# A change to a kernel

A Trainium2 kernel in raw Bass. Each change is traced through the code before it is run; then its result is given, and at the end why.

## The inputs

From the reference program:

~~~python
D_MODEL = 1024
BATCH = 1
SEQ = 512
DEPTH = 1
DEC_BATCH = 8
DEC_SEQ = 1
PAST_LEN = 4096
PAGE_SIZE = 128
N_META = 16
POOL_WIDTH = D_MODEL // 2
POOL_WINDOWS = (2, 4, 8, 16)
N_POOL_GROUPS = len(POOL_WINDOWS)
POOL_GROUP = POOL_WIDTH // N_POOL_GROUPS
POOL_STATE = max(POOL_WINDOWS) - 1
HEAD_DIM = 64
N_HEADS = (D_MODEL // 2) // HEAD_DIM
N_KV_HEADS = 2
GQA_GROUP = N_HEADS // N_KV_HEADS
ATTN_WIDTH = N_HEADS * HEAD_DIM
KV_WIDTH = N_KV_HEADS * HEAD_DIM
MIX_WIDTH = POOL_WIDTH + ATTN_WIDTH
IN_WIDTH = POOL_WIDTH + ATTN_WIDTH + 2 * KV_WIDTH
WINDOW = 128
BLOCK = 128
ROPE_DIM = HEAD_DIM // 4
ROPE_THETA = 500000.0
D_FF = ((8 * D_MODEL // 3 + 127) // 128) * 128
EPS = 1e-6
SCALE = HEAD_DIM ** -0.5
NEG_INF = -1e30
kernel_name = 'hymba_pool_swa_sink_macaron_step'
_drawn_inputs = setup_inputs
def setup_inputs(seed: int = 0) -> dict:
    key = jax.random.key(seed)
    ks = jax.random.split(key, 24)
    nrm = lambda k, shape, scale: scale * jax.random.normal(k, shape, jnp.float32)
    gain = lambda k, shape: 1.0 + 0.05 * jax.random.normal(k, shape, jnp.float32)
    n_win = min(WINDOW, PAST_LEN)
    return {
        'x_prompt': nrm(ks[0], (BATCH, SEQ, D_MODEL), 1.0),
        'x_sample': nrm(ks[1], (DEC_BATCH, DEC_SEQ, D_MODEL), 1.0),
        'state_pool': nrm(ks[2], (DEPTH, DEC_BATCH, POOL_STATE, POOL_WIDTH), 1.0),
        'cache_k': nrm(ks[3], (DEPTH, DEC_BATCH, n_win, N_KV_HEADS, HEAD_DIM), 1.0),
        'cache_v': nrm(ks[4], (DEPTH, DEC_BATCH, n_win, N_KV_HEADS, HEAD_DIM), 1.0),
        'meta_tokens': nrm(ks[5], (N_META, D_MODEL), 1.0),
        'ffn1_norm': gain(ks[6], (DEPTH, D_MODEL)),
        'ffn1_w_gate': nrm(ks[7], (DEPTH, D_MODEL, D_FF), D_MODEL ** -0.5),
        'ffn1_w_up': nrm(ks[8], (DEPTH, D_MODEL, D_FF), D_MODEL ** -0.5),
        'ffn1_w_down': nrm(ks[9], (DEPTH, D_FF, D_MODEL), D_FF ** -0.5),
        'mix_norm': gain(ks[10], (DEPTH, D_MODEL)),
        'w_in': nrm(ks[11], (DEPTH, D_MODEL, IN_WIDTH), D_MODEL ** -0.5),
        'q_norm': gain(ks[12], (DEPTH, HEAD_DIM)),
        'k_norm': gain(ks[13], (DEPTH, HEAD_DIM)),
        'attn_sinks': nrm(ks[14], (DEPTH, N_HEADS), 1.0),
        'pool_w': nrm(ks[15], (DEPTH, N_POOL_GROUPS, POOL_GROUP, POOL_GROUP), POOL_GROUP ** -0.5),
        'pool_scale': gain(ks[16], (DEPTH, POOL_WIDTH)),
        'w_out': nrm(ks[17], (DEPTH, MIX_WIDTH, D_MODEL), MIX_WIDTH ** -0.5),
        'ffn2_norm': gain(ks[18], (DEPTH, D_MODEL)),
        'ffn2_w_gate': nrm(ks[19], (DEPTH, D_MODEL, D_FF), D_MODEL ** -0.5),
        'ffn2_w_up': nrm(ks[20], (DEPTH, D_MODEL, D_FF), D_MODEL ** -0.5),
        'ffn2_w_down': nrm(ks[21], (DEPTH, D_FF, D_MODEL), D_FF ** -0.5),
    }
def setup_inputs(seed=0):
    import zlib
    import numpy as np
    out = dict(_drawn_inputs(seed))
    spreads = {}
    factors = {'q_norm': 8.0, 'attn_sinks': 8.0, 'ffn2_norm': 3.401}
    for name, (base, spread) in spreads.items():
        noise = np.random.default_rng([zlib.crc32(name.encode()), seed]).standard_normal(out[name].shape)
        drawn = base * np.exp(spread * noise) if base else spread * noise
        out[name] = __import__('jax').numpy.asarray(drawn.astype(out[name].dtype))
    for name, factor in factors.items():
        out[name] = (out[name] * factor).astype(out[name].dtype)
    return out
~~~

## The kernel

This version passes the check below. Parts that the changes do not touch are left out, as marked.

~~~python
import math
from contextlib import ExitStack
import numpy as np
import concourse.bass as bass
from concourse import mybir
ALU = mybir.AluOpType
ACT = mybir.ActivationFunctionType
F32 = mybir.dt.float32
F32R = mybir.dt.float32r
BF16 = mybir.dt.bfloat16
AX = mybir.AxisListType.X
P = 128
D = 1024
KD = D // P
F = 2816
KF = F // P
META, SEQ, NDEC = 16, 512, 8
TP = META + SEQ
NT = TP + NDEC
NH_ALL = NT // 2
NOUT = SEQ + NDEC
NH_OUT = NOUT // 2
HD = 64
HEADS, KVH = 8, 2
GQ = HEADS // KVH
WIN = 128
POOLW = 512
# ... lines 28 to 33 stand in the diff
PAST = 4096
ROPE = HD // 4
# ... lines 36 to 42 stand in the diff
DOWN_T = KF // 2
# ... lines 44 to 52 left out
MIX = ["k", "v", "q0", "q1", "q2", "q3", "u0", "u1", "u2", "u3"]
# ... lines 54 to 61 stand in the diff
        q = U_IN <= u < U_OUT and MIX[u - U_IN][0] == "q"
        total[u % RAW] += OUT_LOADS if U_OUT <= u < U_A2 else KVH if q else 1
# ... lines 64 to 68 left out
def build(nc, a):
# ... lines 70 to 75 left out
    def place(name, shape, dt=F32, offset=None):
        size = int(np.prod(shape[1:])) * (2 if dt == BF16 else 4)
        size = (size + 31) // 32 * 32
        o = at[0] if offset is None else offset
        if offset is None:
            at[0] += size
            assert at[0] <= ARENA, (name, at[0])
        return nc.alloc_sbuf_tensor_at(name, list(shape), dt, offset=base + o), o + size
    xT, _ = place("xT", [P, KD, NT])
    xhi_at = at[0]
    xhi, _ = place("xhi", [P, KD, NT], F32R)
    xlo, _ = place("xlo", [P, KD, NT], F32R)
    h_at = at[0]
    hhi, _ = place("hhi", [P, KF, NT], F32R)
    hlo, _ = place("hlo", [P, KF, NT], F32R)
    h_end = at[0]
    raw, _ = place("raw", [P, RAW, DOWN_T, P])
# ... lines 93 to 107 stand in the diff
    eps, _ = place("eps", [P, 1])
    dsum, _ = place("dsum", [P, NDEC])
    small, _ = place("small", [P, 2, 32])
    gains, _ = place("gains", [P, N_GAIN])
    sink, _ = place("sink", [P, HEADS])
    nsink, _ = place("nsink", [P, HEADS])
    ssink, _ = place("ssink", [HD, 2])
    o = h_at
# ... lines 116 to 122 stand in the diff
    o = h_at
    cosT, o = place("cosT", [P, NT], offset=o)
# ... lines 125 to 127 left out
    ckT, _ = place("ckT", [P, NDEC, P], offset=ck_at)
# ... lines 129 to 131 left out
    qT, o = place("qT", [P, GQ, NOUT], offset=o)
    kT, o = place("kT", [P, PAD + NT], offset=o)
    vT, o = place("vT", [P, PAD + NT], offset=o)
    tok, o = place("tok", [P, 2 * 512], offset=o)
    stT, o = place("stT", [P, NG, NDEC, STATE + 1], offset=o)
    mhi, o = place("mhi", [P, KD, NOUT], F32R, offset=o)
    mlo, o = place("mlo", [P, KD, NOUT], F32R, offset=o)
# ... lines 139 to 149 stand in the diff
    prob, _ = place("prob", [P, 2, GQ, 2 * P], offset=prob_at)
# ... lines 151 to 154 left out
    ps = ctx.enter_context(nc.psum_tensor("ps", [P, 8, 512], F32))
    pair = [ps[:, 0:2, :], ps[:, 2:4, :]]
    nsum = ps[:, 4:6, :]
    turn = ps[:, 6:8, :]
    scorebank = [ps[:, 2:4, :], ps[:, 4:6, :]]
    def sem(name):
        return ctx.enter_context(nc.semaphore(name))
    x_loaded = [sem(f"x_loaded{c}") for c in range(5)]
    consts_loaded = sem("consts_loaded")
# ... lines 164 to 166 left out
    wlo_ready = sem("wlo_ready")
# ... lines 168 to 178 stand in the diff
    sqsum_ready = sem("sqsum_ready")
    sqsum_zero = sem("sqsum_zero")
# ... lines 181 to 186 stand in the diff
    hlo_ready = sem("hlo_ready")
    zg_ready = sem("zg_ready")
# ... lines 189 to 191 left out
    rot_ready = sem("rot_ready")
    qk_ready = sem("qk_ready")
    pads_zero = sem("pads_zero")
    tok_ready = sem("tok_ready")
# ... lines 196 to 222 left out
    E_MIX = E_B1 + KD
# ... lines 224 to 228 left out
    E_USE = {u: E_MIX + i for i, u in enumerate(PAIR_USES)}
    before = {}
    for i, u in enumerate(PAIR_USES):
        prev = [v for v in PAIR_USES[:i] if pair_of[v] == pair_of[u]]
        before[u] = E_USE[prev[-1]] + 1 if prev else E_MIX - 1 + pair_of[u]
    filled = {u: i + 1 for i, u in enumerate(extra)}
    summed_at = {0: 1, 1: 3, 2: 6, 3: 10}
    def up_to(const, slope=0, it=None):
# ... lines 237 to 242 stand in the diff
        if it is None:
            return t[:, d, c0:c0 + w]
        return t[:, :, :].rearrange("p k n -> p (k n)")[:, bass.ds((it * step + d) * NT + c0, w)]
    def gain(g, d, it):
# ... lines 247 to 252 stand in the diff
        first = P - META
        sp.dma_start(xtok[0:META, 0, :], a["meta"]).then_inc(x_loaded[0], 16)
        sp.dma_start(xtok[META:P, 0, :], a["xp"][0:first, :]).then_inc(x_loaded[0], 16)
# ... lines 256 to 263 left out
        def load(c, src, it=None):
# ... lines 265 to 311 left out
        for dst, src in ((cosT[:], a["cos"]), (sinT[:], a["sin"]),
                         (ck[0:WIN - 1], a["ck"][:, 1:WIN, :].rearrange("b t c -> t b c")),
                         (cv[0:WIN - 1], a["cv"][:, 1:WIN, :].rearrange("b t c -> t b c")),
                         (state[0:NDEC * STATE], a["state"].rearrange("b t c -> (b t) c")),
                         (poolw[:], a["pool_w"].rearrange("g c e -> c g e"))):
            sp.dma_start(dst, src).then_inc(mixin_loaded, 16)
        for dst, src in ((a["o_ks"][:, 0:WIN - 1, :], a["ck"][:, 1:WIN, :]),
                         (a["o_vs"][:, 0:WIN - 1, :], a["cv"][:, 1:WIN, :]),
                         (a["o_ps"][:, 0:STATE - 1, :], a["state"][:, 1:STATE, :])):
# ... lines 321 to 352 left out
    def _(pe):
        def product(c, it, slope, dst, tiles, hi, lo, k0, kall, c0, n, wait_k=None, ks=None):
            if ks is None or ks[0] == 0:
                pe.wait_ge(wlo_ready, up_to(c + 1, slope, it))
            for kk in ks or range(tiles):
# ... lines 358 to 360 left out
                for w, x in ((whi, hi), (whi, lo), (wlo, hi)):
                    for s in range(2):
                        last = nc.tensor.matmul(
                            dst[:, s, 0:n], w[:, c % 2, kk, :], x[:, k, c0 + s * n:c0 + (s + 1) * n],
# ... lines 365 to 373 stand in the diff
            if c >= 2:
                pe.wait_ge(evacuated, c - 1)
            dst = pair[(c + 1) % 2].rearrange("p s n -> p (s n)")
            for k in range(KD):
# ... lines 378 to 396 stand in the diff
                if ks is None or ks[0] == 0:
                    pe.wait_ge(evacuated, up_to(ea + 2 * f + j - 1, 2, it))
                product(ua + 2 * f + j, it, 2, pair[j], KD, xhi, xlo, 0, KD, c0, n, wait_k, ks)
            def x_there(k):
                pe.wait_ge(xlo_ready, s["x0"] + k + 1)
            gate_or_up(0, None, [0, 1, 2, 3, 4, 5], wait_k=x_there)
# ... lines 403 to 408 stand in the diff
            gate_or_up(1, None, f=KF - 1)
# ... lines 410 to 442 left out
        def project(m, ks=None, wait_k=None):
            name = MIX[m]
            if ks is None or ks[0] == 0:
                pe.wait_ge(evacuated, before[name])
# ... lines 447 to 479 stand in the diff
        for b in range(NBLK):
            nc.tensor.transpose(flat[:, b * P:(b + 1) * P], vT[:, b * P:(b + 1) * P], ident[:, :])
# ... lines 482 to 497 stand in the diff
            return pair[pair_of[name]]
# ... lines 499 to 521 left out
        def scores(i):
# ... lines 523 to 530 stand in the diff
            for j in range(GQ):
# ... lines 532 to 576 left out
        def decode_attend():
# ... lines 578 to 580 left out
            for g in range(KVH):
                rows = slice(g * HD, (g + 1) * HD)
                for b in range(NDEC):
                    c = (g * NDEC + b) * GQ
                    last = nc.tensor.matmul(dst[rows, g, b * GQ:(b + 1) * GQ], cv[:, b, rows],
# ... lines 586 to 592 stand in the diff
        pool_map(0)
# ... lines 594 to 623 left out
        for d in range(KD):
# ... lines 625 to 630 left out
            def mixed_there(k):
                if d == 0 and k == NG:
                    pe.wait_ge(olo_ready, 2 * QT)
            product(U_OUT + d, None, 0, pair[d % 2], KD, mhi, mlo, 0, KD, 0, NH_OUT, mixed_there)
# ... lines 635 to 648 stand in the diff
            if c >= 2:
                act.wait_ge(unit_done, up_to(c - 1, slope, it))
            nc.scalar.copy(whi[:, c % 2, 0:t, :], raw[:, c % RAW, 0:t, :]).then_inc(whi_ready, 1)
# ... lines 652 to 661 stand in the diff
            if c:
# ... lines 663 to 678 stand in the diff
            def step_a(f, it=None):
                split_hi(ua + 2 * f + 2, it)
                act.wait_ge(evacuated, up_to(ea + 2 * f + 1, 4, it))
                nc.scalar.activation(act_gate[:, cols], gate[:, cols], ACT.Silu).then_inc(silu_ready, 1)
# ... lines 683 to 718 left out
                    step_b(1, it)
# ... lines 720 to 726 stand in the diff
            c0, n = (0, NH_ALL) if x == 0 else (META, NH_OUT)
            act.wait_ge(evacuated, E_USE[MIX[x + (x > 0)]] + 1)
            if x >= 2:
                act.wait_ge(rot_filled, x - 1)
# ... lines 731 to 744 stand in the diff
                act.wait_ge(probs_turned, i - 1)
# ... lines 746 to 752 stand in the diff
            act.wait_ge(probs_turned, i + 1)
            if i >= 1:
                act.wait_ge(attended, i)
            nc.scalar.copy(probT[:, 0, :], turn[:, 0, :]).then_inc(probT_a, 1)
# ... lines 757 to 762 left out
        def pool_hi(g):
            act.wait_ge(pair_filled, filled[f"P{g}"])
            nc.scalar.activation(halves(mhi[:, g, :], NH_OUT), pair[0][:, :, 0:NH_OUT], ACT.Copy,
                                 scale=gains[:, G_POOL + g:G_POOL + g + 1]).then_inc(phi_ready, 1)
# ... lines 767 to 786 stand in the diff
# ... lines 787 to 791 left out
# ... lines 792 to 798 stand in the diff
# ... lines 799 to 805 left out
        for i in range(3, 2 * QT):
# ... lines 807 to 813 left out
            if i == 5:
                act.wait_ge(pair_filled, filled["so"])
                for g in range(KVH):
                    rows = slice(g * HD, (g + 1) * HD)
                    last = nc.scalar.copy(mhi[rows, NG:NG + GQ, SEQ:NOUT],
                                          pair[0][rows, g, 0:NDEC * GQ].rearrange("p (b j) -> p j b", b=NDEC))
                last.then_inc(dohi_ready, 1)
        for d in range(KD):
# ... lines 822 to 828 stand in the diff
            act.wait_ge(y_sent[r], 32 * (KD // 2))
    @block.vector
    def _(dve):
        steps = [0]
        def chain(ins):
# ... lines 834 to 852 stand in the diff
            nc.vector.tensor_tensor(wlo[:, c % 2, 0:t, :], raw[:, c % RAW, 0:t, :],
                                    whi[:, c % 2, 0:t, :].bitcast(F32), ALU.subtract).then_inc(wlo_ready, 1)
        def x_lo(d, g, c0, n, base, it=None):
            dve.wait_ge(xhi_ready, up_to(base + d + 1, 2, it))
# ... lines 857 to 879 stand in the diff
# ... lines 880 to 926 left out
# ... lines 927 to 934 stand in the diff
            dve.wait_ge(unit_done, U_IN + m + 1)
            nc.vector.tensor_tensor(halves(dst, n), pair[pair_of[MIX[m]]][:, :, 0:n],
                                    halves(rstd[:, c0:c0 + 2 * n], n), ALU.mult).then_inc(evacuated, 1)
        def take_z(x):
            c0, n = (0, NH_ALL) if x == 0 else (META, NH_OUT)
            dve.wait_ge(zg_ready, x) if x else None
            scaled(x + (x > 0), gate[:, c0:c0 + 2 * n], c0, n)
        def rotate(x):
# ... lines 943 to 957 stand in the diff
# ... lines 958 to 980 left out
        def maxima(i):
            s = i % 2
            g = i % 2
# ... lines 984 to 990 stand in the diff
# ... lines 991 to 1012 left out
# ... lines 1013 to 1030 stand in the diff
        rotate(2)
# ... lines 1032 to 1038 left out
        nc.vector.tensor_copy(ckT[:, :, 0:WIN - 1],
                              pair[1].rearrange("p s n -> p (s n)").rearrange("p (b k) -> p b k", b=NDEC)[
# ... lines 1041 to 1046 stand in the diff
                              ).then_inc(evacuated, 1)
        dve.wait_ge(evacuated, E_USE["st"] + 1)
# ... lines 1049 to 1065 left out
        maxima(2)
# ... lines 1067 to 1073 stand in the diff
        pool_mean(2)
        dve.wait_ge(dexp_ready, 1)
        nc.vector.tensor_tensor(dsmall[:, 5:6], dsmall[:, 3:4], dsmall[:, 4:5], ALU.add).then_inc(evacuated, 1)
        dve.wait_ge(evacuated, E_USE["sr"] + 1)
# ... lines 1078 to 1092 left out
        for i in range(3, 2 * QT):
# ... lines 1094 to 1104 left out
            if i == 5:
# ... lines 1106 to 1112 left out
                last.then_inc(evacuated, 1)
        for d in range(KD):
            dve.wait_ge(unit_done, U_OUT + d + 1)
            x_d = halves(xT[:, d, META:NT], NH_OUT)
# ... lines 1117 to 1124 stand in the diff
    def _(pool):
        def square(d, e0, c0, n, done, it=None):
            pool.wait_ge(evacuated, up_to(e0 + d + 1, 1, it))
            x_d = tile(xT, d, it, c0, 2 * n, 1)
            nc.gpsimd.tensor_tensor(sq[:, c0:c0 + 2 * n], x_d, x_d, ALU.mult).then_inc(sq_ready, 1)
            pool.wait_ge(sq_ready, up_to(done + d + 1, 1, it))
# ... lines 1131 to 1136 stand in the diff
            square(0, E_B1, 0, NH_ALL, 0, it)
        pool.wait_ge(unit_done, U_IN)
        nc.gpsimd.memset(kT[:, 0:PAD], 0.0).then_inc(pads_zero, 1)
# ... lines 1140 to 1142 left out
        pool.wait_ge(nsum_filled, 2)
        nc.gpsimd.memset(sqsum[:, :], 0.0).then_inc(sqsum_zero, 1)
        pool.wait_ge(mixin_loaded, 16 * 6)
# ... lines 1146 to 1158 stand in the diff
            pool.wait_ge(evacuated, E_USE[f"u{g}"] + 1)
            if g:
                pool.wait_ge(pooled, g)
            src = up[:, g % 2, :]
            for s in range(g + 1):
# ... lines 1164 to 1168 left out
                src = dst
        pool.wait_ge(sqsum_zero, 2)
        with pool.Fori(0, KD) as it:
            square(0, E_OUT, META, NH_OUT, KD, it)
# ... lines 1173 to 1179 stand in the diff
        for i in range(half):
# ... lines 1181 to 1183 left out
    masks = [np.where(m, 0.0, NEG).astype(np.float32) for m in (band & (j >= PAD), band)]
# ... lines 1185 to 1187 left out
    cos, sin = np.ones((P, NT), np.float32), np.zeros((P, NT), np.float32)
    for h in range(0, P, HD):
# ... lines 1190 to 1196 stand in the diff
# ... lines 1197 to 1224 left out
~~~

## The check

Each version is built for the chip and then run in the instruction-level simulator with its race detector on. The run must end, and the outputs must be finite and agree with the reference within bounds. A version can fail by a data race, a semaphore race, a deadlock, NaN or inf, wrong values, a read of memory that it has not written, or a refusal by the build. The simulator fills memory that was never written with NaN and refuses most reads of bytes that still belong to an earlier tile. The race detector takes semaphore waits and drains, with what follows from them, as order. Queue order serves between TensorE's matmuls and transposes, except in the row-tile case below; on another engine it does not order a compute instruction's write after an earlier compute instruction's read, whatever the distance. It also counts as data races, when nothing orders them, two engines on one PSUM bank and 32-partition quadrant, reads included; two matmuls from different row tiles of one tiling mode into one bank and quadrant; and two Pool instructions in which different Q7 cores both read or both write the same 16 partitions, the cores being counted from each operand's start partition. A wait on an engine's compute instruction covers its earlier compute instructions. Most reads of SBUF or PSUM bytes last written under another tensor's name are refused, padding included.

## Change 1, to the kernel above

~~~diff
--- before.py
+++ after.py
@@ -28,6 +28,7 @@
 NG = 4
 WINDOWS = (2, 4, 8, 16)
 STATE = 15
+BLKS = 6
 PAD = (-META) % P
 NBLK = (PAD + TP) // P
 QT = SEQ // P
@@ -36,7 +37,7 @@
 EPS = 1e-6
 SCALE = HD ** -0.5
 NEG = -1e30
-N_CONST = 13
+N_CONST = 9
 G_POOL, G_Q, G_K = 3 * KD, 3 * KD + NG, 3 * KD + NG + 1
 N_GAIN = G_K + 1
 RAW = 4
@@ -54,8 +55,7 @@
 PAIR_USES = ["k", "v", "q0", "q1", "q2", "q3", "u0", "ck", "st", "u1", "P0", "ss", "u2", "P1",
              "sr", "u3", "P2", "sp", "P3", "so"]
 PAIR1 = {"v", "q1", "q3", "ck", "st"}
-NS_USES = ["ffn1", "mix", "k", "tok", "q0", "q1", "q2", "q3"]
-ROT_USES = ["k", "q0", "q1", "q2", "q3"]
+NORMS = ["ffn1", "mix", "k", "q", "ffn2"]
 def raw_counts():
     count, total = [], [0] * RAW
     for u in range(U_END):
@@ -93,15 +93,18 @@
     whi, _ = place("whi", [P, 2, DOWN_T, P], F32R)
     wlo, _ = place("wlo", [P, 2, DOWN_T, P], F32R)
     rstd, _ = place("rstd", [P, NT])
-    rms, _ = place("rms", [P, NT])
     gate, _ = place("gate", [P, NT])
     act_gate, _ = place("act_gate", [P, NT])
     hid, _ = place("hid", [P, NT])
     sq, _ = place("sq", [P, NT])
     sqsum, _ = place("sqsum", [P, NT])
     ident, _ = place("ident", [P, P])
-    ones, _ = place("ones", [P, P])
-    headsum, _ = place("headsum", [P, P])
+    ones, _ = place("ones", [P, 1])
+    headsel, _ = place("headsel", [P, 2])
+    nrm, _ = place("nrm", [P, 2, 2 * BLKS])
+    qnrm, _ = place("qnrm", [P, 2, GQ * QT * KVH])
+    dnrm, _ = place("dnrm", [HD, 2])
+    eps64, _ = place("eps64", [P, 1])
     swap, _ = place("swap", [P, P])
     identb, _ = place("identb", [P, P], BF16)
     maskb, _ = place("maskb", [P, 2, 2 * P], BF16)
@@ -116,7 +119,6 @@
     xtok, o = place("xtok", [P, 5, D], offset=o)
     junk, o = place("junk", [P, D], offset=o)
     maskf, o = place("maskf", [P, 2, 2 * P], offset=o)
-    diag, o = place("diag", [P, 5, P], offset=o)
     ssq, o = place("ssq", [P, 5], offset=o)
     grow, o = place("grow", [N_GAIN, P], offset=o)
     srow, o = place("srow", [1, HD], offset=o)
@@ -139,11 +141,13 @@
     utok, o = place("utok", [32, POOLW], offset=o)
     up, o = place("up", [P, 2, 16 + NT], offset=o)
     wsum, o = place("wsum", [P, 2, 16 + NT], offset=o)
+    knrm, _ = place("knrm", [P, BLKS, P], offset=o)
     probT, o = place("probT", [P, 2, GQ * P], offset=o)
     dscoreT, o = place("dscoreT", [P, HD], offset=o)
     dprobT, o = place("dprobT", [P, HD], offset=o)
     dprob, o = place("dprob", [HD, P], offset=o)
     dsmall, o = place("dsmall", [HD, 8], offset=o)
+    dzsq, o = place("dzsq", [P, NDEC, GQ], offset=o)
     prob_at = o
     zg, o = place("zg", [P, 2, NT], offset=prob_at)
     zsq, o = place("zsq", [P, 2, NT], offset=o)
@@ -168,11 +172,16 @@
     unit_done = sem("unit_done")
     evacuated = sem("evacuated")
     consts_made = sem("consts_made")
+    masks_loaded = sem("masks_loaded")
+    masks_made = sem("masks_made")
     gains_turned = sem("gains_turned")
     gains_ready = sem("gains_ready")
     x_turned = sem("x_turned")
     ssq_ready = sem("ssq_ready")
-    diag_ready = sem("diag_ready")
+    ident_loaded = sem("ident_loaded")
+    spread = sem("spread")
+    rstd_ready = sem("rstd_ready")
+    ssq_set = sem("ssq_set")
     xhi_ready = sem("xhi_ready")
     xlo_ready = sem("xlo_ready")
     sq_ready = sem("sq_ready")
@@ -181,6 +190,7 @@
     nsum_filled = sem("nsum_filled")
     root_ready = sem("root_ready")
     inv_ready = sem("inv_ready")
+    tok_filled = sem("tok_filled")
     silu_ready = sem("silu_ready")
     silu_scaled = sem("silu_scaled")
     hhi_ready = sem("hhi_ready")
@@ -237,6 +247,8 @@
         return const if it is None else const + it * slope
     STAGES = [dict(ua=U_A1, ub=U_B1, ea=E_A1, eb=E_B1, c0=0, n=NH_ALL, f0=0, x0=0, w=(0, 1)),
               dict(ua=U_A2, ub=U_B2, ea=E_A2, eb=E_B2, c0=META, n=NH_OUT, f0=KF, x0=2 * KD, w=(2, 3))]
+    def blocks(c0, n):
+        return [(h, o) for h in range(2) for o in (0, P, n - P)]
     def halves(tile2d, n):
         return tile2d.rearrange("p (s n) -> p s n", n=n)
     def tile(t, d, it, c0, w, step=2):
@@ -247,6 +259,12 @@
         if it is None:
             return gains[:, g * KD + d:g * KD + d + 1]
         return gains[:, bass.ds(it * 2 + g * KD + d, 1)]
+    def qscale(i, j=None):
+        t, g = divmod(i, KVH)
+        if j is not None:
+            c = (j * QT + t) * KVH + g
+            return qnrm[:, 1, c:c + 1]
+        return qnrm[:, 1, :].rearrange("p (j t g) -> p j t g", j=GQ, t=QT)[:, :, t, g]
     block = ctx.enter_context(nc.Block())
     @block.sync
     def _(sp):
@@ -365,9 +383,7 @@
                             start=(k == 0 and w is whi and x is hi), stop=(k == kall - 1 and w is wlo))
             if not ks or ks[-1] == tiles - 1:
                 last.then_inc(unit_done, 1)
-        pe.wait_ge(consts_made, 3)
-        nc.tensor.transpose(turn[:, 0, 0:N_GAIN], grow[:, :], ident[0:N_GAIN, 0:N_GAIN])
-        nc.tensor.transpose(turn[0:HD, 1, 0:1], srow[0:1, :], ident[0:1, 0:1]).then_inc(gains_turned, 1)
+        pe.wait_ge(ident_loaded, 16)
         for c in range(5):
             rows = P if c < 4 else NT - 4 * P
             pe.wait_ge(x_loaded[c], 16 if 0 < c < 4 else 32)
@@ -378,19 +394,29 @@
                 last = nc.tensor.transpose(dst[:, k * P:k * P + rows], xtok[0:rows, c, k * P:(k + 1) * P],
                                            ident[0:rows, 0:rows])
             last.then_inc(x_turned, 1)
+            if c == 0:
+                pe.wait_ge(consts_made, 5)
+                nc.tensor.transpose(turn[:, 0, 0:N_GAIN], grow[:, :], ident[0:N_GAIN, 0:N_GAIN])
+                nc.tensor.transpose(turn[0:HD, 1, 0:1], srow[0:1, :], ident[0:1, 0:1]).then_inc(gains_turned, 1)
         flat = nsum.rearrange("p s n -> p (s n)")
+        pe.wait_ge(inv_ready, 1)
         for c in range(5):
             rows = P if c < 4 else NT - 4 * P
-            pe.wait_ge(diag_ready, c + 1)
-            last = nc.tensor.matmul(flat[:, c * P:c * P + rows], ones[0:rows, :], diag[0:rows, c, 0:rows],
-                                    start=True, stop=True)
-        last.then_inc(nsum_filled, 1)
+            last = nc.tensor.transpose(flat[:, c * P:c * P + rows],
+                                       nrm[0:rows, 1, c:c + 1].to_broadcast([rows, P]), ident[0:rows, 0:rows])
+        last.then_inc(spread, 1)
         def norm_sums(i, c0, n):
             pe.wait_ge(sqsum_ready, KD * i)
-            for s in range(2):
-                last = nc.tensor.matmul(nsum[:, s, 0:n], ones[:, :], sqsum[:, c0 + s * n:c0 + (s + 1) * n],
+            for b, (h, o) in enumerate(blocks(c0, n)):
+                col = c0 + h * n + o
+                last = nc.tensor.matmul(nsum[:, 0, b:b + 1], sqsum[:, col:col + P], ones[:, :],
                                         start=True, stop=True)
             last.then_inc(nsum_filled, 1)
+        def norm_spread(i, c0, n, inv):
+            pe.wait_ge(inv_ready, inv)
+            for b, (h, o) in enumerate(blocks(c0, n)):
+                last = nc.tensor.transpose(nsum[:, h, o:o + P], nrm[:, 1, b:b + 1].to_broadcast([P, P]), ident[:, :])
+            last.then_inc(spread, 1)
         def ffn_products(s, second):
             ua, ub, ea, eb, c0, n = (s[x] for x in ("ua", "ub", "ea", "eb", "c0", "n"))
             def gate_or_up(j, it, ks=None, f=0, wait_k=None):
@@ -403,6 +429,8 @@
             if second:
                 norm_sums(2, c0, n)
             gate_or_up(0, None, [6, 7], wait_k=x_there)
+            if second:
+                norm_spread(2, c0, n, 5)
             with pe.Fori(0, KF - 1) as it:
                 gate_or_up(1, it)
                 gate_or_up(0, it, f=1)
@@ -447,33 +475,56 @@
             q = name[0] == "q"
             product(U_IN + m, None, 0, pair[pair_of[name]], KD, xhi, xlo, 0, KD,
                     META if q else 0, NH_OUT if q else NH_ALL, wait_k, ks)
-        def head_norm(x):
+        def rotated(x):
             c0, n = (0, NH_ALL) if x == 0 else (META, NH_OUT)
             pe.wait_ge(zg_ready, x + 1)
-            if x == 1:
-                pe.wait_ge(tok_ready, 2)
-            else:
-                pe.wait_ge(root_ready, x + 2)
-            for s in range(2):
-                last = nc.tensor.matmul(nsum[:, s, 0:n], headsum[:, :], zsq[:, x % 2, c0 + s * n:c0 + (s + 1) * n],
-                                        start=True, stop=True)
-            last.then_inc(nsum_filled, 1)
             if x >= 1:
                 pe.wait_ge(sin_ready, x)
             for s in range(2):
                 last = nc.tensor.matmul(turn[:, s, 0:n], swap[:, :], zg[:, x % 2, c0 + s * n:c0 + (s + 1) * n],
                                         start=True, stop=True)
             last.then_inc(rot_filled, 1)
+        def k_sums():
+            pe.wait_ge(zg_ready, 1)
+            pe.wait_ge(rstd_ready, 2)
+            for b, (h, o) in enumerate(blocks(0, NH_ALL)):
+                col = h * NH_ALL + o
+                last = nc.tensor.matmul(nsum[:, 0, 2 * b:2 * b + 2], zsq[:, 0, col:col + P], headsel[:, :],
+                                        start=True, stop=True)
+            last.then_inc(nsum_filled, 1)
+        def k_spread():
+            pe.wait_ge(inv_ready, 3)
+            for b, (h, o) in enumerate(blocks(0, NH_ALL)):
+                src = knrm[:, b, :]
+                last = nc.tensor.transpose(nsum[:, h, o:o + P], src, ident[:, :])
+            last.then_inc(spread, 1)
+        def q_sums(j):
+            if j == 0:
+                pe.wait_ge(tok_ready, 2)
+            for t in range(QT):
+                c = (j * QT + t) * KVH
+                nc.tensor.matmul(nsum[:, 0, c:c + KVH], zsq[:, (j + 1) % 2, META + t * P:META + (t + 1) * P],
+                                 headsel[:, :], start=True, stop=True)
+            if j == GQ - 1:
+                for g in range(KVH):
+                    rows = slice(g * HD, (g + 1) * HD)
+                    last = nc.tensor.matmul(nsum[g * NDEC * GQ:(g + 1) * NDEC * GQ, 1, 0:1], dzsq[rows, :, :],
+                                            headsel[rows, g:g + 1], start=True, stop=True)
+                last.then_inc(nsum_filled, 1)
         def x_there(k):
             pe.wait_ge(xlo_ready, KD + k + 1)
+        half = [[0, 1, 2, 3], [4, 5, 6, 7]]
         project(0, [0, 1, 2, 3, 4, 5], x_there)
         norm_sums(1, 0, NH_ALL)
         project(0, [6, 7], x_there)
+        norm_spread(1, 0, NH_ALL, 2)
         project(1)
-        head_norm(0)
-        project(2)
-        project(3)
-        pe.wait_ge(root_ready, 3)
+        k_sums()
+        rotated(0)
+        project(2, half[0])
+        k_spread()
+        project(2, half[1])
+        project(3, half[0])
         pe.wait_ge(qk_ready, 1)
         pe.wait_ge(evacuated, E_USE["v"] + 1)
         pe.wait_ge(pads_zero, 2)
@@ -482,16 +533,19 @@
         nc.tensor.transpose(flat[:, 5 * P:6 * P], kT[:, PAD + TP - WIN:PAD + TP], ident[:, :])
         nc.tensor.transpose(flat[0:NDEC, 6 * P:7 * P], vT[:, PAD + TP:PAD + NT], ident[:, :])
         nc.tensor.transpose(flat[0:NDEC, 7 * P:8 * P], kT[:, PAD + TP:PAD + NT], ident[:, :]
-                            ).then_inc(nsum_filled, 1)
-        half = [[0, 1, 2, 3], [4, 5, 6, 7]]
+                            ).then_inc(tok_filled, 1)
+        project(3, half[1])
         project(4, half[0])
-        head_norm(1)
+        q_sums(0)
+        rotated(1)
         project(4, half[1])
         project(5, half[0])
-        head_norm(2)
+        q_sums(1)
+        rotated(2)
         project(5, half[1])
         project(6, half[0])
-        head_norm(3)
+        q_sums(2)
+        rotated(3)
         project(6, half[1])
         def use(name):
             pe.wait_ge(evacuated, before[name])
@@ -523,8 +577,8 @@
             t, g = divmod(i, 2)
             rows = slice(g * HD, (g + 1) * HD)
             if i < 2:
-                pe.wait_ge(qk_ready, 5)
-                pe.wait_ge(root_ready, 7)
+                pe.wait_ge(rot_ready, 5)
+                pe.wait_ge(root_ready, 4)
                 pe.wait_ge(evacuated, E_USE["st"] + 1)
             else:
                 pe.wait_ge(olo_ready, i - 1)
@@ -586,7 +640,8 @@
                                             dprobT[:, c:c + GQ], start=True, stop=True)
             last.then_inc(pair_filled, 1)
         turn_cache()
-        head_norm(4)
+        q_sums(3)
+        rotated(4)
         turn_state()
         project(7)
         scores(0)
@@ -635,14 +690,10 @@
         ffn_products(STAGES[1], True)
     @block.scalar
     def _(act):
-        for dst, src in ((ident[:], a["const"][:, 0:P]), (headsum[:], a["const"][:, P:2 * P]),
-                         (swap[:], a["const"][:, 2 * P:3 * P]), (maskf[:], a["const"][:, 3 * P:7 * P]),
-                         (grow[0:KD, :], a["n1"]), (grow[KD:2 * KD, :], a["nm"]),
-                         (grow[2 * KD:3 * KD, :], a["n2"]), (grow[3 * KD:3 * KD + NG, :], a["pool_scale"]),
-                         (grow[G_Q:G_Q + 1, 0:HD], a["qn"]), (grow[G_Q:G_Q + 1, HD:P], a["qn"]),
-                         (grow[G_K:G_K + 1, 0:HD], a["kn"]), (grow[G_K:G_K + 1, HD:P], a["kn"]),
-                         (sink[:], a["sinks"].to_broadcast([P, HEADS]))):
-            act.dma_start(dst, src).then_inc(consts_loaded, 16)
+        act.dma_start(ident[:], a["const"][:, 0:P]).then_inc(ident_loaded, 16)
+        def late_consts():
+            act.dma_start(swap[:], a["const"][:, P:2 * P]).then_inc(masks_loaded, 16)
+            act.dma_start(maskf[:], a["const"][:, 2 * P:6 * P]).then_inc(masks_loaded, 16)
         def split_hi(c, it=None, slope=4):
             t = tiles_of(c)
             act.wait_ge(raw_loaded[c % RAW], up_to(16 * rawc[c], 16, it))
@@ -652,10 +703,15 @@
         def x_hi(d, g, c0, n, base, it=None):
             nc.scalar.activation(tile(xhi, d, it, c0, 2 * n), tile(xT, d, it, c0, 2 * n), ACT.Copy,
                                  scale=gain(g, d, it)).then_inc(xhi_ready, 1)
-        def root(i, c0, n, wait):
+        def root(dst, src, mean, wait):
             act.wait_ge(nsum_filled, wait)
-            nc.scalar.activation(halves(rms[:, c0:c0 + 2 * n], n), nsum[:, :, 0:n], ACT.Sqrt,
-                                 scale=1.0 / D, bias=eps[:, 0:1]).then_inc(root_ready, 1)
+            return nc.scalar.activation(dst, src, ACT.Sqrt, scale=1.0 / mean, bias=eps[0:dst.shape[0], 0:1])
+        def norm(i, c0, n):
+            root(nrm[:, 0, 0:BLKS], nsum[:, 0, 0:BLKS], D, (1, 4)[i - 1]).then_inc(root_ready, 1)
+            act.wait_ge(spread, (2, 4)[i - 1])
+            nc.scalar.copy(halves(rstd[:, c0:c0 + 2 * n], n), nsum[:, :, 0:n]).then_inc(rstd_ready, 1)
+        act.wait_ge(ssq_set, 1)
+        act.wait_ge(consts_made, 4)
         for c in range(5):
             rows = P if c < 4 else NT - 4 * P
             act.wait_ge(x_loaded[c], 16 if 0 < c < 4 else 32)
@@ -663,16 +719,19 @@
                 act.wait_ge(ssq_ready, c)
             nc.scalar.activation(junk[0:rows, :], xtok[0:rows, c, :], ACT.Square,
                                  accum_out=ssq[0:rows, c:c + 1]).then_inc(ssq_ready, 1)
+        act.wait_ge(ssq_ready, 5)
+        nc.scalar.activation(nrm[:, 0, 0:5], ssq[:, :], ACT.Sqrt, scale=1.0 / D, bias=eps[:, 0:1]
+                             ).then_inc(root_ready, 1)
         split_hi(0)
-        split_hi(1)
-        act.wait_ge(consts_made, 3)
-        act.wait_ge(nsum_filled, 1)
-        nc.scalar.activation(rms[:, :], nsum.rearrange("p s n -> p (s n)")[:, 0:NT], ACT.Sqrt,
-                             scale=1.0 / D, bias=eps[:, 0:1]).then_inc(root_ready, 1)
         act.wait_ge(gains_ready, 1)
         act.wait_ge(evacuated, 5)
         for d in range(KD):
             x_hi(d, 0, 0, NH_ALL, 0)
+            if d == 3:
+                split_hi(1)
+        act.wait_ge(spread, 1)
+        nc.scalar.copy(rstd[:, :], nsum.rearrange("p s n -> p (s n)")[:, 0:NT]).then_inc(rstd_ready, 1)
+        late_consts()
         def ffn_act(s, second):
             ua, ub, ea, eb, c0, n = (s[x] for x in ("ua", "ub", "ea", "eb", "c0", "n"))
             cols = slice(c0, c0 + 2 * n)
@@ -720,7 +779,7 @@
             step_b(KD - 2)
             step_b(KD - 1)
         ffn_act(STAGES[0], False)
-        root(1, 0, NH_ALL, 2)
+        norm(1, 0, NH_ALL)
         def split_next(m):
             split_hi(U_IN + m + 2)
         def spread_z(x):
@@ -731,14 +790,10 @@
                 act.wait_ge(cos_ready, x - 1)
             nc.scalar.activation(zg[:, x % 2, c0:c0 + 2 * n], gate[:, c0:c0 + 2 * n], ACT.Copy,
                                  scale=gains[:, G_Q + (x == 0):G_Q + (x == 0) + 1])
-            nc.scalar.activation(zsq[:, x % 2, c0:c0 + 2 * n], gate[:, c0:c0 + 2 * n], ACT.Square
-                                 ).then_inc(zg_ready, 1)
-        def head_root(x):
-            c0, n = (0, NH_ALL) if x == 0 else (META, NH_OUT)
-            act.wait_ge(nsum_filled, x + 3 + (x > 0))
-            act.wait_ge(inv_ready, x + 2)
-            nc.scalar.activation(halves(rms[:, c0:c0 + 2 * n], n), nsum[:, :, 0:n], ACT.Sqrt,
-                                 scale=1.0 / HD, bias=eps[:, 0:1]).then_inc(root_ready, 1)
+            sq_x = nc.scalar.activation(zsq[:, x % 2, c0:c0 + 2 * n], gate[:, c0:c0 + 2 * n], ACT.Square)
+            if x:
+                sq_x = nc.scalar.activation(dzsq[:, :, x - 1], gate[:, TP:NT], ACT.Square)
+            sq_x.then_inc(zg_ready, 1)
         def exps(i):
             act.wait_ge(nmax_ready, i + 1)
             if i >= 2:
@@ -746,7 +801,7 @@
             s = i % 2
             for j in range(GQ):
                 nc.scalar.activation(prob[:, s, j, :], scorebank[s][:, j // 2, (j % 2) * 2 * P:(j % 2 + 1) * 2 * P],
-                                     ACT.Exp, scale=SCALE, bias=small[:, s, 4 + j:5 + j],
+                                     ACT.Exp, scale=qscale(i, j), bias=small[:, s, 4 + j:5 + j],
                                      accum_out=small[:, s, 12 + j:13 + j])
             nc.scalar.activation(small[:, s, 16:20], small[:, s, 8:12], ACT.Exp).then_inc(exp_ready, 1)
         def out_probT(i):
@@ -767,20 +822,20 @@
         split_next(0)
         spread_z(0)
         split_next(1)
-        head_root(0)
+        root(nrm[:, 0, :], nsum[:, 0, 0:2 * BLKS], HD, 2).then_inc(root_ready, 1)
         split_next(2)
         spread_z(1)
         split_next(3)
         spread_z(2)
-        head_root(1)
         split_next(4)
         spread_z(3)
-        head_root(2)
         split_next(5)
         spread_z(4)
-        head_root(3)
         split_next(6)
-        head_root(4)
+        act.wait_ge(nsum_filled, 3)
+        nc.scalar.activation(qnrm[:, 0, :], nsum[:, 0, 0:GQ * QT * KVH], ACT.Sqrt, scale=1.0, bias=eps64[:, 0:1])
+        nc.scalar.activation(dnrm[:, 0:1], nsum[0:HD, 1, 0:1], ACT.Sqrt, scale=1.0, bias=eps64[0:HD, 0:1]
+                             ).then_inc(root_ready, 1)
         split_next(7)
         pool_hi(0)
         exps(0)
@@ -792,7 +847,7 @@
         pool_hi(1)
         exps(2)
         act.wait_ge(dnmax_ready, 1)
-        nc.scalar.activation(dprob[:, :], pair[0][0:HD, 0, 0:P], ACT.Exp, scale=SCALE, bias=dsmall[:, 1:2],
+        nc.scalar.activation(dprob[:, :], pair[0][0:HD, 0, 0:P], ACT.Exp, scale=dnrm[:, 1:2], bias=dsmall[:, 1:2],
                              accum_out=dsmall[:, 3:4])
         nc.scalar.activation(dsmall[:, 4:5], dsmall[:, 2:3], ACT.Exp).then_inc(dexp_ready, 1)
         out_hi(1)
@@ -822,7 +877,7 @@
             split_hi(U_OUT + d + 2)
             act.wait_ge(evacuated, E_OUT + d + 1)
             x_hi(d, 2, META, NH_OUT, 2 * KD)
-        root(2, META, NH_OUT, 9)
+        norm(2, META, NH_OUT)
         act.wait_ge(mix_sent, 16 * 9)
         ffn_act(STAGES[1], True)
         for r in range(2):
@@ -834,19 +889,13 @@
             steps[0] += 1
             ins.then_inc(step, 1)
             dve.wait_ge(step, steps[0])
-        nc.vector.memset(ones[:, :], 1.0).then_inc(consts_made, 1)
+        nc.vector.memset(ssq[:, :], 1.0).then_inc(ssq_set, 1)
+        nc.vector.memset(ones[:, :], 1.0)
+        for g in range(KVH):
+            for h in range(KVH):
+                nc.vector.memset(headsel[g * HD:(g + 1) * HD, h:h + 1], float(g == h))
         nc.vector.memset(eps[:, :], EPS).then_inc(consts_made, 1)
-        dve.wait_ge(consts_loaded, 16 * N_CONST)
-        nc.vector.tensor_copy(identb[:, :], ident[:, :])
-        nc.vector.tensor_copy(maskb[:], maskf[:])
-        nc.vector.tensor_scalar(nsink[:, :], sink[:, :], -1.0, None, ALU.mult)
-        nc.vector.tensor_copy(srow[0:1, :].rearrange("p (g b j) -> p g b j", g=KVH, b=NDEC),
-                              sink[0:1, :].rearrange("p (g o j) -> p g o j", g=KVH, o=1).to_broadcast(
-                                  [1, KVH, NDEC, GQ])).then_inc(consts_made, 1)
-        dve.wait_ge(gains_turned, 1)
-        nc.vector.tensor_copy(gains[:, :], turn[:, 0, 0:N_GAIN])
-        nc.vector.tensor_copy(ssink[:, 0:1], turn[0:HD, 1, 0:1])
-        nc.vector.tensor_scalar(ssink[:, 1:2], turn[0:HD, 1, 0:1], -1.0, None, ALU.mult).then_inc(gains_ready, 1)
+        nc.vector.memset(eps64[:, :], EPS * HD).then_inc(consts_made, 1)
         def split_lo(c, it=None, slope=4):
             t = tiles_of(c)
             dve.wait_ge(whi_ready, up_to(c + 1, slope, it))
@@ -857,23 +906,38 @@
             nc.vector.scalar_tensor_tensor(out=tile(xlo, d, it, c0, 2 * n), in0=tile(xT, d, it, c0, 2 * n),
                                            scalar=gain(g, d, it), in1=tile(xhi, d, it, c0, 2 * n).bitcast(F32),
                                            op0=ALU.mult, op1=ALU.subtract).then_inc(xlo_ready, 1)
-        def invert(i, dst, c0, n):
-            dve.wait_ge(root_ready, i + 1)
-            nc.vector.reciprocal(dst[:, c0:c0 + 2 * n], rms[:, c0:c0 + 2 * n]).then_inc(inv_ready, 1)
+        def invert(i, dst, src):
+            dve.wait_ge(root_ready, i)
+            nc.vector.reciprocal(dst, src).then_inc(inv_ready, 1)
+        def gains_out():
+            dve.wait_ge(consts_loaded, 16 * N_CONST)
+            nc.vector.tensor_scalar(nsink[:, :], sink[:, :], -1.0, None, ALU.mult).then_inc(consts_made, 1)
+            nc.vector.tensor_copy(srow[0:1, :].rearrange("p (g b j) -> p g b j", g=KVH, b=NDEC),
+                                  sink[0:1, :].rearrange("p (g o j) -> p g o j", g=KVH, o=1).to_broadcast(
+                                      [1, KVH, NDEC, GQ])).then_inc(consts_made, 1)
+        def gains_in():
+            dve.wait_ge(gains_turned, 1)
+            nc.vector.tensor_copy(gains[:, :], turn[:, 0, 0:N_GAIN])
+            nc.vector.tensor_copy(ssink[:, 0:1], turn[0:HD, 1, 0:1])
+            nc.vector.tensor_scalar(ssink[:, 1:2], turn[0:HD, 1, 0:1], -1.0, None, ALU.mult).then_inc(gains_ready, 1)
+        gains_out()
         for c in range(5):
             rows = P if c < 4 else NT - 4 * P
             dve.wait_ge(x_turned, c + 1)
             src = pair[(c + 1) % 2].rearrange("p s n -> p (s n)").rearrange("p (k n) -> p k n", k=KD)
             nc.vector.tensor_copy(xT[:, :, c * P:c * P + rows], src[:, :, 0:rows]).then_inc(evacuated, 1)
-            dve.wait_ge(ssq_ready, c + 1)
-            nc.vector.tensor_scalar(diag[0:rows, c, 0:rows], ident[0:rows, 0:rows], ssq[0:rows, c:c + 1], None,
-                                    ALU.mult).then_inc(diag_ready, 1)
+            if c == 1:
+                gains_in()
         split_lo(0)
-        split_lo(1)
+        invert(1, nrm[:, 1, 0:5], nrm[:, 0, 0:5])
         for d in range(KD):
             x_lo(d, 0, 0, NH_ALL, 0)
-        invert(0, rstd, 0, NH_ALL)
-        dve.wait_ge(inv_ready, 1)
+            if d == 3:
+                split_lo(1)
+        dve.wait_ge(masks_loaded, 32)
+        nc.vector.tensor_copy(identb[:, :], ident[:, :])
+        nc.vector.tensor_copy(maskb[:], maskf[:]).then_inc(masks_made, 1)
+        dve.wait_ge(rstd_ready, 1)
         def ffn_vector(s, second):
             ua, ub, ea, eb, c0, n, f0 = (s[x] for x in ("ua", "ub", "ea", "eb", "c0", "n", "f0"))
             cols = slice(c0, c0 + 2 * n)
@@ -927,8 +991,8 @@
             step_b(KD - 2)
             step_b(KD - 1)
         ffn_vector(STAGES[0], False)
-        invert(1, rstd, 0, NH_ALL)
-        dve.wait_ge(inv_ready, 2)
+        invert(2, nrm[:, 1, 0:BLKS], nrm[:, 0, 0:BLKS])
+        dve.wait_ge(rstd_ready, 2)
         def split_next(m):
             split_lo(U_IN + m + 2)
         def scaled(m, dst, c0, n):
@@ -943,15 +1007,15 @@
             c0, n = (0, NH_ALL) if x == 0 else (META, NH_OUT)
             cols = slice(c0, c0 + 2 * n)
             if x:
-                dve.wait_ge(qk_ready, x)
-            invert(x + 2, act_gate, c0, n)
+                dve.wait_ge(rot_ready, x)
             dve.wait_ge(rot_filled, x + 1)
             nc.vector.tensor_tensor(halves(sq[:, cols], n), turn[:, :, 0:n], halves(sinT[:, cols], n),
                                     ALU.mult).then_inc(sin_ready, 1)
-            dve.wait_ge(rot_ready, x + 1)
-            dve.wait_ge(inv_ready, x + 3)
-            dst = kT[:, PAD:PAD + NT] if x == 0 else qT[:, x - 1, :]
-            nc.vector.tensor_tensor(dst, hid[:, cols], act_gate[:, cols], ALU.mult).then_inc(qk_ready, 1)
+            if x == 0:
+                dve.wait_ge(rot_ready, 1)
+                dve.wait_ge(spread, 3)
+                nc.vector.tensor_tensor(halves(kT[:, PAD:PAD + NT], n), halves(hid[:, cols], n), nsum[:, :, 0:n],
+                                        ALU.mult).then_inc(qk_ready, 1)
         def pool_mean(g):
             w = WINDOWS[g]
             src = up[:, g % 2, :]
@@ -984,7 +1048,8 @@
             dve.wait_ge(scored, i + 1)
             sc = scorebank[s].rearrange("p s (j k) -> p (s j) k", k=2 * P)
             chain(nc.vector.tensor_reduce(small[:, s, 0:4], sc, AX, ALU.max))
-            chain(nc.vector.scalar_tensor_tensor(out=small[:, s, 4:8], in0=small[:, s, 0:4], scalar=-SCALE,
+            chain(nc.vector.tensor_tensor(small[:, s, 28:32], small[:, s, 0:4], qscale(i), ALU.mult))
+            chain(nc.vector.scalar_tensor_tensor(out=small[:, s, 4:8], in0=small[:, s, 28:32], scalar=-1.0,
                                                  in1=nsink[:, g * GQ:(g + 1) * GQ], op0=ALU.mult, op1=ALU.min))
             nc.vector.tensor_tensor(small[:, s, 8:12], small[:, s, 4:8], sink[:, g * GQ:(g + 1) * GQ], ALU.add
                                     ).then_inc(nmax_ready, 1)
@@ -1013,18 +1078,22 @@
         take_z(0)
         split_next(0)
         scaled(1, vT[:, PAD:PAD + NT], 0, NH_ALL)
-        dve.wait_ge(evacuated, E_USE["v"] + 1)
         split_next(1)
+        dve.wait_ge(root_ready, 3)
+        chain(nc.vector.reciprocal(nrm[:, 1, :], nrm[:, 0, :]))
+        nc.vector.tensor_copy(knrm[:, :, :].rearrange("p b (g e) -> p (b g) e", g=KVH),
+                              nrm[:, 1, :].rearrange("p (c o) -> p c o", o=1).to_broadcast([P, KVH * BLKS, HD])
+                              ).then_inc(inv_ready, 1)
         dve.wait_ge(mixin_loaded, 16 * 6)
         rotate(0)
         take_z(1)
         split_next(2)
-        take_z(2)
-        split_next(3)
-        dve.wait_ge(nsum_filled, 4)
+        dve.wait_ge(tok_filled, 1)
         tokps = nsum.rearrange("p s n -> p (s n)")
         nc.vector.tensor_copy(tok[:, 0:6 * P], tokps[:, 0:6 * P]).then_inc(tok_ready, 1)
         nc.vector.tensor_copy(tok[0:NDEC, 6 * P:8 * P], tokps[0:NDEC, 6 * P:8 * P]).then_inc(tok_ready, 1)
+        take_z(2)
+        split_next(3)
         rotate(1)
         take_z(3)
         split_next(4)
@@ -1041,6 +1110,10 @@
                                   :, :, 0:WIN - 1]).then_inc(evacuated, 1)
         nc.vector.tensor_copy(ckT[:, :, WIN - 1], kT[:, PAD + TP:PAD + NT]).then_inc(newk_placed, 1)
         rotate(4)
+        dve.wait_ge(root_ready, 4)
+        nc.vector.reciprocal(qnrm[:, 1, :], qnrm[:, 0, :])
+        nc.vector.reciprocal(dnrm[:, 1:2], dnrm[:, 0:1]).then_inc(inv_ready, 1)
+        dve.wait_ge(inv_ready, 4)
         dve.wait_ge(pair_filled, filled["st"])
         nc.vector.tensor_copy(stT[:, :, :, 0:STATE],
                               pair[1][:, 0, 0:NG * NDEC * STATE].rearrange("p (g b t) -> p g b t", g=NG, b=NDEC)
@@ -1067,7 +1140,8 @@
         pool_lo(1)
         dve.wait_ge(pair_filled, filled["sr"])
         chain(nc.vector.tensor_reduce(dsmall[:, 0:1], pair[0][0:HD, 0, 0:P], AX, ALU.max))
-        chain(nc.vector.scalar_tensor_tensor(out=dsmall[:, 1:2], in0=dsmall[:, 0:1], scalar=-SCALE,
+        chain(nc.vector.tensor_tensor(dsmall[:, 7:8], dsmall[:, 0:1], dnrm[:, 1:2], ALU.mult))
+        chain(nc.vector.scalar_tensor_tensor(out=dsmall[:, 1:2], in0=dsmall[:, 7:8], scalar=-1.0,
                                              in1=ssink[:, 1:2], op0=ALU.mult, op1=ALU.min))
         nc.vector.tensor_tensor(dsmall[:, 2:3], dsmall[:, 1:2], ssink[:, 0:1], ALU.add).then_inc(dnmax_ready, 1)
         normalise(2)
@@ -1117,8 +1191,8 @@
             nc.vector.tensor_tensor(x_d, pair[d % 2][:, :, 0:NH_OUT], x_d, ALU.add).then_inc(evacuated, 1)
             split_lo(U_OUT + d + 2)
             x_lo(d, 2, META, NH_OUT, 2 * KD)
-        invert(7, rstd, META, NH_OUT)
-        dve.wait_ge(inv_ready, 8)
+        invert(5, nrm[:, 1, 0:BLKS], nrm[:, 0, 0:BLKS])
+        dve.wait_ge(rstd_ready, 3)
         dve.wait_ge(mix_sent, 16 * 9)
         ffn_vector(STAGES[1], True)
     @block.gpsimd
@@ -1131,6 +1205,12 @@
             nc.gpsimd.tensor_tensor(sqsum[:, c0:c0 + 2 * n], sqsum[:, c0:c0 + 2 * n], sq[:, c0:c0 + 2 * n],
                                     ALU.add).then_inc(sqsum_ready, 1)
             pool.wait_ge(sqsum_ready, up_to(done + d + 1, 1, it))
+        for dst, src in ((grow[0:KD, :], a["n1"]), (grow[KD:2 * KD, :], a["nm"]),
+                         (grow[2 * KD:3 * KD, :], a["n2"]), (grow[3 * KD:3 * KD + NG, :], a["pool_scale"]),
+                         (grow[G_Q:G_Q + 1, 0:HD], a["qn"]), (grow[G_Q:G_Q + 1, HD:P], a["qn"]),
+                         (grow[G_K:G_K + 1, 0:HD], a["kn"]), (grow[G_K:G_K + 1, HD:P], a["kn"]),
+                         (sink[:], a["sinks"].to_broadcast([P, HEADS]))):
+            pool.dma_start(dst, src).then_inc(consts_loaded, 16)
         nc.gpsimd.memset(sqsum[:, :], 0.0).then_inc(sqsum_zero, 1)
         pool.wait_ge(sqsum_zero, 1)
         with pool.Fori(0, KD) as it:
@@ -1146,13 +1226,15 @@
         for x in range(5):
             cols = slice(0 if x == 0 else META, NT)
             pool.wait_ge(zg_ready, x + 1)
-            if x:
-                pool.wait_ge(qk_ready, x)
+            if x == 1:
+                pool.wait_ge(qk_ready, 1)
             nc.gpsimd.tensor_tensor(hid[:, cols], zg[:, x % 2, cols], cosT[:, cols], ALU.mult
                                     ).then_inc(cos_ready, 1)
             pool.wait_ge(cos_ready, x + 1)
             pool.wait_ge(sin_ready, x + 1)
-            nc.gpsimd.tensor_tensor(hid[:, cols], hid[:, cols], sq[:, cols], ALU.add).then_inc(rot_ready, 1)
+            dst = hid[:, :] if x == 0 else qT[:, x - 1, :]
+            nc.gpsimd.tensor_tensor(dst, hid[:, cols], sq[:, cols], ALU.add).then_inc(rot_ready, 1)
+            pool.wait_ge(rot_ready, x + 1)
         pool.wait_ge(pads_zero, 4)
         done = 0
         for g in range(NG):
@@ -1173,7 +1255,6 @@
     ctx.close()
 def constants():
     eye = np.eye(P, dtype=np.float32)
-    headsum = np.kron(np.eye(P // HD), np.ones((HD, HD))).astype(np.float32)
     swap = np.zeros((P, P), np.float32)
     half = ROPE // 2
     for h in range(0, P, HD):
@@ -1190,7 +1271,7 @@
         for b, sign in ((0, -1), (half, 1)):
             cos[h + b:h + b + half] = np.cos(ang)
             sin[h + b:h + b + half] = sign * np.sin(ang)
-    return {"const": np.concatenate([eye, headsum, swap, *masks], 1), "cos": cos, "sin": sin}
+    return {"const": np.concatenate([eye, swap, *masks], 1), "cos": cos, "sin": sin}
 def kernel(**inputs):
     import numpy as _np
     import concourse.bacc as _bacc
~~~

### Trace

1. The diff, hunk by hunk.
 - Constants: `BLKS = 6`, `N_CONST = 9`, `NORMS`; `NS_USES`, `ROT_USES` removed.
 - SBUF: `rms`, `headsum`, `diag` go; `ones` becomes [P,1]; `headsel`, `nrm`, `qnrm`, `dnrm`, `eps64`, `knrm`, `dzsq` arrive. `knrm` is placed at `o` without advancing it, so it overlays `probT` and what follows.
 - Semaphores: `masks_loaded`, `masks_made`, `ident_loaded`, `spread`, `rstd_ready`, `ssq_set`, `tok_filled` arrive; `diag_ready` goes.
 - PE: identity wait, gains transposes after x block 0, rows spread by transpose, norm sums as columns, `rotated`, `k_sums`, `k_spread`, `q_sums`.
 - ACT: fewer DMAs, `late_consts`, `root`, `norm`, `dzsq`, exponent scale from `qscale`.
 - DVE: constants, `gains_out`, `gains_in`, mask casts, knrm, qnrm, maxima.
 - Pool: constant DMAs, q rotation written into `qT`.

2. Startup constants. DVE increments `consts_made` at `eps` (1), `eps64` (2), `nsink` (3), `srow` (4): four increments are printed. PE has `pe.wait_ge(consts_made, 5)` and ACT `act.wait_ge(consts_made, 4)`. Are there five? Reading the added lines again: `memset(eps...).then_inc(consts_made, 1)`, `memset(eps64...).then_inc(consts_made, 1)`, `nsink ... .then_inc(consts_made, 1)`, `srow ... .then_inc(consts_made, 1)`. The old kernel's increments were `ones`, `eps`, `srow`: three, matching its wait of 3. The `ones` increment is in a removed line; the new `ones` memset has none, and neither do the four `headsel` memsets.

3. Does another line add the fifth? The memsets of `ssq` increments `ssq_set`; mask casts increment `masks_made`; Pool's startup increments `consts_loaded` and `sqsum_zero`. In the old code the full count of 3 was met by the three printed lines and the wait was exactly 3, so an unseen increment is not needed to explain it; had one existed that could land before `srow`'s, a wait of 3 would not have proved that `srow` was written, which the old transpose needed. The left-out DVE lines (880–926, 958–980, 991–1012, and the stretches between 1032 and 1112) are in `ffn_vector`, pooling, normalisation, `out_probT`, `out_lo` and the later calls, all unchanged and after `gains_in`.

4. Follow the wait. PE transposes x block 0, increments `x_turned` to 1, then stands at `consts_made >= 5` with the value at most 4. `gains_turned` is not incremented. DVE evacuates c=0, then for c=1 waits `x_turned >= 2`, which only PE can give after its wait. ACT meets `consts_made >= 4`, squares the x blocks, splits unit 0, and stops at `gains_ready >= 1`. Pool stops at `evacuated >= E_B1 + 1`-style waits. No engine can move: the wait is unsatisfiable on every schedule.

5. ACT's wait of 4 seen against DVE: `gains_out` comes before the loop and needs `consts_loaded` 144 = 16·9; Pool issues 2+1+1+4+1 = 9 DMAs: rows `n1`, `nm`, `n2`, `pool_scale`, `qn` twice, `kn` twice, sinks. That count agrees. So 4 is reached, and the shortage is one.

6. `ident` alone is on `ident_loaded` with 16, and PE waits 16. `swap` and `maskf` reach 32 on `masks_loaded`, and DVE waits 32 before the casts. `maskf` lies in the h area; the hlo/hhi writers would need `masks_made`, and its consumer is not in a printed changed line: ACT's FFN body is partly left out. DVE itself writes nothing over it before the casts, but ACT's or another engine's `hhi` write depends on left-out lines. That place stays open.

7. `ssq` for c=4 uses 24 rows (536 − 512); `memset(ssq, 1.0)` fills the rest, and ACT waits `ssq_set`. ACT's Sqrt reads `nrm` destination [P,5] from `ssq`, finite. DVE waits `root_ready` 1 and writes `nrm[:,1,0:5]`; PE waits `inv_ready` 1. Closed.

8. Norm spread, by hand with n=268: blocks at o=0, 128, 140, overlapping by 116 columns; the third rewrites the same values. `nsum[:,0,b]` columns are sums over 128 tokens, and the spread overwrites them after ACT's `root_ready` through `inv_ready`. `nsum_filled` runs 1 (mix), 2 (k), 3 (q), 4 (ffn2), matching `(1, 4)`, 2 and 3. Pool's `nsum_filled, 2` sits after k sums, later than mix sums, so the `sqsum` clear is safe. `spread` counts 1, 2, 3, 4 with ACT's waits 1, 2, 4 and DVE's 3 agree. `inv_ready` counts 1, 2, 3, 4, 5 agree with PE's 1, 2, 3, 5; `root_ready` counts 1 to 5 agree with DVE's.

9. `q_sums(3)` decode rows: `nsum[0:32]` and `[32:64]`, bank 5, K=64 from partitions 0 and 64. They are different row tiles but different quadrants of the bank, so that pair is not a same-quadrant conflict. The identity of `qscale`: the root is Sqrt(sum + 64·EPS), whose reciprocal equals the head rstd times 1/8 = `SCALE`. Values agree; `dnrm` likewise.

10. Weighing. The certain fault is the wait of 5 on `consts_made` against four increments, met right after x block 0 on every schedule. The open question over `maskf` in step 6 lies later and cannot be met first. The forecast is a hang at startup, with ACT, DVE and PE all stalled around `gains_turned`.

Verdict before the run: it deadlocks (chance of passing: 4 in 100).

### Result

The version deadlocked.

~~~text
DeadlockException: Deadlock detected!
simulate(): machine quiescent with 37 timeline(s) still parked — deadlock:
  core 0 I-3085: parked on SemWait { wait: SyncWait { sync_type: semaphore, id: 119, ant_name: Some("gains_ready"), wait_mode: sem_ge_imm, wait_value: Some(1), wait_reg: None }, receive_overhead_ns: 4 }
  core 0 I-3712: parked on SemWait { wait: SyncWait { sync_type: semaphore, id: 120, ant_name: Some("x_turned"), wait_mode: sem_ge_imm, wait_value: Some(2), wait_reg: None }, receive_overhead_ns: 7 }
  core 0 I-392: parked on SemWait { wait: SyncWait { sync_type: semaphore, id: 115, ant_name: Some("consts_made"), wait_mode: sem_ge_imm, wait_value: Some(5), wait_reg: None }, receive_overhead_ns: 29 }
[cut]
~~~

## Trying a fix

Steps 2 to 4 found it: I-392 is PE's `consts_made` wait of 5 against four increments, the fourth covering `grow` and `srow`. The wait must be 4. Behind it, `q_sums(j)` reads `zsq` without the `zg_ready` wait of j + 2 that `head_norm` had; that is restored.

~~~diff
--- before.py
+++ after.py
@@ -396,5 +396,5 @@
             last.then_inc(x_turned, 1)
             if c == 0:
-                pe.wait_ge(consts_made, 5)
+                pe.wait_ge(consts_made, 4)
                 nc.tensor.transpose(turn[:, 0, 0:N_GAIN], grow[:, :], ident[0:N_GAIN, 0:N_GAIN])
                 nc.tensor.transpose(turn[0:HD, 1, 0:1], srow[0:1, :], ident[0:1, 0:1]).then_inc(gains_turned, 1)
@@ -500,4 +500,5 @@
             last.then_inc(spread, 1)
         def q_sums(j):
+            pe.wait_ge(zg_ready, j + 2)
             if j == 0:
                 pe.wait_ge(tok_ready, 2)
~~~

The fourth increment follows the wait on all nine constant DMAs and every earlier VectorE memset, so 4 is both reachable and sufficient. The added `zg_ready` wait cannot stall anything new, because `rotated(j + 1)` asks for the same count immediately afterwards. It orders the reads of `zsq` and `dzsq` after ScalarE's squares. The remaining risk is a hidden race or a scratch column clash in left-out lines. Chance of passing: 82 in 100.

The patched version passed the check.

The pass confirms that four counts on `consts_made` suffice and that no further fault trips the check; the patched version was not run on a chip. The first edit cures the hang and gives up nothing of the change. The `zg_ready` wait in `q_sums` restores an order that the code needs, but no run tested it alone. One more place could be tidied: ACT waits for count 4, where `eps` needs only 1.

## Why change 1 failed

The rule is in the code: a greater-or-equal wait needs increments that add up to its count, and one engine parked on a missing count holds up those that wait on its later work. A chip would hang too; the Trainium skill's page on debugging hangs names unsatisfiable semaphore waits as a cause. Before the change, the count and the wait agreed, because the `ones` memset still incremented the semaphore.

The trace in hindsight. The forecast was right, and steps 2 to 4 decided it. Two statements off that path are wrong and decide nothing. Step 1 has `knrm` overlay `probT` and what follows, but `knrm` takes 6·128·4 = 3072 bytes and lies wholly inside the 4096 of `probT`. Step 8 calls the `nsum[:,0,b]` columns sums over 128 tokens, but each holds, for 128 tokens, the sum over the partitions.

Step 6 rested on left-out FFN lines and stayed open. The patched version passed with no wait on `masks_made` added before the `hhi` or `hlo` writes, so the remark that those writers would need `masks_made` does not hold; they are likely ordered after the casts through later DVE increments. Step 4's Pool stop depends on the unprinted value of `E_B1`.

Step 9 checked `q_sums` for tiles and scale but not for order. In the failing version `q_sums(j)` reads `zsq` before the `zg_ready` wait in `rotated(j + 1)`. By the code that is a race with ACT's squares, but the hang came first and no run shows it; the patched version has the wait.

To carry over. When a change adds, merges or removes instructions that increment a semaphore, or alters a wait on it, list every increment that is left and compare the total with the largest wait on it, then follow which engines that wait holds up.
